# A change to a kernel

A Trainium2 kernel in raw Bass. Each change is traced through the code before it is run; then its result is given, and at the end why.

## The inputs

From the reference program:

~~~python
D_MODEL = 1024
BATCH = 1
SEQ = 512
DEPTH = 1
HEAD_DIM = 64
N_ATTN_HEADS = 8
ATTN_WIDTH = N_ATTN_HEADS * HEAD_DIM
N_CONV_GROUPS = 8
CONV_WIDTH = D_MODEL - ATTN_WIDTH
CONV_K = 3
IN_WIDTH = 3 * ATTN_WIDTH + 3 * CONV_WIDTH
DILATED_BRANCHES = ((128, 1), (512, 4), (2048, 16))
MAX_HALF = max(w // 2 for w, _ in DILATED_BRANCHES)
Q_BLOCK = 128
N_EXPERTS = 32
TOP_K = 4
D_FF = D_MODEL
SWIGLU_ALPHA = 1.702
SWIGLU_LIMIT = 7.0
EXPERT_BLOCK = 256
RMS_EPS = 1e-5
NEG_INF = -1e30
kernel_name = "hybrid_dilated_attn_shortconv_moe_encoder"
_drawn_inputs = setup_inputs
def setup_inputs(seed: int = 0) -> dict:
    key = jax.random.key(seed)
    ks = jax.random.split(key, 16)
    f32 = jnp.float32
    def gain(k, n):
        return jnp.ones((DEPTH, n), f32) + 0.02 * jax.random.normal(k, (DEPTH, n), f32)
    return {
        "x": jax.random.normal(ks[0], (BATCH, SEQ, D_MODEL), f32),
        "mix_norm_g": gain(ks[1], D_MODEL),
        "w_in": jax.random.normal(ks[2], (DEPTH, D_MODEL, IN_WIDTH), f32) * D_MODEL ** -0.5,
        "conv_w": jax.random.normal(ks[3], (DEPTH, CONV_K, CONV_WIDTH), f32) * CONV_K ** -0.5,
        "attn_out_norm_g": gain(ks[4], ATTN_WIDTH),
        "conv_out_norm_g": gain(ks[5], CONV_WIDTH),
        "w_out": jax.random.normal(ks[6], (DEPTH, D_MODEL, D_MODEL), f32) * D_MODEL ** -0.5,
        "ffn_norm_g": gain(ks[7], D_MODEL),
        "w_router": jax.random.normal(ks[8], (DEPTH, D_MODEL, N_EXPERTS), f32) * D_MODEL ** -0.5,
        "b_router": 0.01 * jax.random.normal(ks[9], (DEPTH, N_EXPERTS), f32),
        "w_gate_up": jax.random.normal(ks[10], (DEPTH, N_EXPERTS, D_MODEL, 2 * D_FF), f32) * D_MODEL ** -0.5,
        "b_gate_up": 0.01 * jax.random.normal(ks[11], (DEPTH, N_EXPERTS, 2 * D_FF), f32),
        "w_down": jax.random.normal(ks[12], (DEPTH, N_EXPERTS, D_FF, D_MODEL), f32) * D_FF ** -0.5,
        "b_down": 0.01 * jax.random.normal(ks[13], (DEPTH, N_EXPERTS, D_MODEL), f32),
        "final_norm_g": jnp.ones((D_MODEL,), f32) + 0.02 * jax.random.normal(ks[14], (D_MODEL,), f32),
    }
def setup_inputs(seed=0):
    import zlib
    import numpy as np
    out = dict(_drawn_inputs(seed))
    spreads = {}
    factors = {'b_gate_up': 8.0, 'b_down': 8.0, 'final_norm_g': 2.873}
    for name, (base, spread) in spreads.items():
        noise = np.random.default_rng([zlib.crc32(name.encode()), seed]).standard_normal(out[name].shape)
        drawn = base * np.exp(spread * noise) if base else spread * noise
        out[name] = __import__('jax').numpy.asarray(drawn.astype(out[name].dtype))
    for name, factor in factors.items():
        out[name] = (out[name] * factor).astype(out[name].dtype)
    return out
~~~

## The kernel

This version passes the check below. Parts that the changes do not touch are left out, as marked.

~~~python
from contextlib import ExitStack
import math
import concourse.bass as bass
from concourse import mybir
P = 128
F32 = mybir.dt.float32
F32R = mybir.dt.float32r
I32 = mybir.dt.int32
U32 = mybir.dt.uint32
ALU = mybir.AluOpType
ACT = mybir.ActivationFunctionType
AX = mybir.AxisListType
SEQ, D_MODEL = 512, 1024
TT = SEQ // P
KD = D_MODEL // P
HEADS, HEAD_DIM = 8, 64
# ... lines 17 to 20 left out
E, TOPK = 32, 4
# ... lines 22 to 26 left out
RAW = 12
GU_CHUNKS = D_MODEL // P
DN_CHUNKS = D_FF // (2 * P)
JOB = GU_CHUNKS + DN_CHUNKS
IN_FLIGHT = 3
BODY = 1
TURNS = BODY * JOB // RAW
FIRST = 2
TILE = 96
GROUP = 32
GROUPS = TILE // GROUP
ENGINES = 16
RUN = TILE // ENGINES
QUARTER = D_MODEL // 4
COLS = P // GROUP
ROUNDS = -(-SEQ // TILE)
PLACES = (ROUNDS + 1) * E
ROWS = TILE * PLACES
NONE = 65535
# ... lines 46 to 56 left out
def build(nc, x, mix_norm_g, w_in, conv_w, attn_out_norm_g, conv_out_norm_g, w_out, ffn_norm_g,
          w_router, b_router, w_gate_up, b_gate_up, w_down, b_down, final_norm_g, out):
    chunks = front_chunks()
    N_IN = len(chunks)
    N_FRONT = N_IN + D_MODEL // (2 * P)
    tiles_of = [TT if c[0] == "v" else 2 for c in chunks]
    first_tile = [sum(tiles_of[:i]) for i in range(N_IN + 1)]
    xn_rows = nc.dram_tensor("xn_rows", (SEQ, D_MODEL), F32, kind="Internal").ap()
    lists = nc.dram_tensor("lists", (ROWS, 2), U32, kind="Internal").ap()
    sum_rows = nc.dram_tensor("sum_rows", (SEQ, D_MODEL), F32, kind="Internal").ap()
    ctx = ExitStack()
    def sb(name, shape, dt=F32):
        return ctx.enter_context(nc.sbuf_tensor(name, shape, dt))
    def sem(name):
        return ctx.enter_context(nc.semaphore(name))
    def overlay(offset, *tensors):
        with ExitStack() as c:
            if offset:
                c.enter_context(nc.sbuf_tensor(f"before_{tensors[0][0]}", [P, offset // 4], F32))
            got = [c.enter_context(nc.sbuf_tensor(n, s, d)) for n, s, d in tensors]
        return got if len(got) > 1 else got[0]
    with ctx:
        raw01 = sb("raw01", [P, RAW_FRONT, CHUNK])
# ... lines 80 to 85 stand in the diff
        g_merge = sb("g_merge", [P, KD])
        g_ffn = sb("g_ffn", [P, KD])
        conv_c = sb("conv_c", [P, 3, NC_])
        stats = sb("stats", [P, 64])
        ss_x, std_x, rstd_x = (stats[:, TT * i:TT * i + TT] for i in range(3))
# ... lines 91 to 93 left out
        ss_s = sb("ss_s", [P, TT, KD])
        max_s = sb("max_s", [P, HEADS * TT])
        neg_max = sb("neg_max", [P, HEADS * TT])
        den = sb("den", [P, HEADS * TT])
        rden = sb("rden", [P, HEADS * TT])
        ones = sb("ones", [P, P])
        gather_list = sb("gather_list", [P, 4], U32)
# ... lines 101 to 106 stand in the diff
        K, W = 1024, 896
        merged = overlay(0, ("merged", [P, KD, SEQ], F32))
        sq_x = overlay(0, ("sq_x", [P, D_MODEL], F32))
        xnT_hi, xnT_lo = overlay(16 * K, ("xnT_hi", [P, KD, SEQ], F32R), ("xnT_lo", [P, KD, SEQ], F32R))
        qk_hi, qk_lo = overlay(48 * K, ("qk_hi", [P, 2, 2, SEQ], F32R), ("qk_lo", [P, 2, 2, SEQ], F32R))
        v_sb = overlay(64 * K, ("v_sb", [P, TT, AW], F32))
        x_sb = overlay(64 * K, ("x_sb", [P, TT, D_MODEL], F32))
        probs, pT = overlay(80 * K, ("probs", [P, TT, SEQ], F32), ("pT", [P, 2, TT, SEQ], F32))
        diff, step4, step16, seen, seen_b, seen_c = overlay(
            80 * K, ("diff", [P, W], I32), ("step4", [P, W], I32), ("step16", [P, W], I32),
            ("seen", [P, W], F32), ("seen_b", [P, W], F32), ("seen_c", [P, W], F32))
        absd, log_m, bias_h, gb_sb, gc_sb, u_sb, z_sb, sq_sb, tap = overlay(
            104 * K, ("absd", [P, W], F32), ("log_m", [P, W], F32), ("bias_h", [P, 2, W], F32),
            ("gb_sb", [P, SEQ], F32), ("gc_sb", [P, SEQ], F32), ("u_sb", [P, 2, SEQ], F32),
            ("z_sb", [P, SEQ + 2], F32), ("sq_sb", [P, 2, SEQ], F32), ("tap", [P, SEQ], F32))
        mT_hi, mT_lo = overlay(16 * K, ("mT_hi", [P, KD, SEQ], F32R), ("mT_lo", [P, KD, SEQ], F32R))
        x1 = overlay(48 * K, ("x1", [P, TT, D_MODEL], F32))
# ... lines 124 to 130 stand in the diff
         iota_e, turn_f, part_i, part_f, before, cnt_f, token, token_1) = overlay(
            92 * K, ("logits", [P, TT, E], F32), ("top_v", [P, TT, 8], F32), ("top_i", [P, TT, 8], U32),
            ("top_f", [P, TT, TOPK], F32), ("gexp", [P, TT, TOPK], F32), ("gsum", [P, 2, TT], F32),
            ("chosen", [P, TT, TOPK, E], F32), ("mask", [P, TT, E], F32), ("rank", [P, TT, E], F32),
            ("dest_f", [P, TT * TOPK], F32), ("dest", [P, TT * TOPK], U32),
            ("entry", [P, TT * TOPK, 2], U32), ("iota_e", [P, E], F32), ("turn_f", [P, TT * TOPK], F32),
            ("part_i", [P, TT * TOPK], I32), ("part_f", [P, TT * TOPK], F32),
            ("before", [P, P], F32), ("cnt_f", [P, 4], F32),
            ("token", [P, TT], F32), ("token_1", [P, TT], F32))
# ... lines 140 to 146 stand in the diff
        y_out, raw_c, raw_d = overlay(64 * K, ("y_out", [P, D_MODEL], F32), ("raw_c", [P, 2, CHUNK], F32),
                                      ("raw_d", [P, 1, CHUNK], F32))
        b_dn, b_row, b_gu, raw_a, raw_e = overlay(98 * K, ("b_dn", [P, 2 * D_FF], F32), ("b_row", [P, 2, QUARTER], F32),
                                     ("b_gu", [P, 2, QUARTER], F32), ("raw_a", [P, 2, CHUNK], F32),
                                     ("raw_e", [P, 1, CHUNK], F32))
        g_fin_row = overlay(92 * K, ("g_fin_row", [P, D_MODEL], F32))
        with ExitStack() as expert_banks:
            gu_bank = expert_banks.enter_context(nc.psum_tensor("gu_bank", [P, GROUPS, 512], F32))
        bank = [ctx.enter_context(nc.psum_tensor(f"bank{i}", [P, 512], F32)) for i in range(8)]
# ... lines 156 to 184 left out
        router_ready = sem("router_ready")
# ... lines 186 to 193 left out
        pick_1_ready, places_1_ready, list_1_ready = sem("pick_1_ready"), sem("places_1_ready"), sem("list_1_ready")
        entry_made, entry_ready = sem("entry_made"), sem("entry_ready")
        extra_ready = sem("extra_ready")
        lists_emptied, lists_ready, lists_held = sem("lists_emptied"), sem("lists_ready"), sem("lists_held")
        b_gu_loaded, b_dn_loaded = sem("b_gu_loaded"), sem("b_dn_loaded")
        b_gu_spread, b_dn_spread = sem("b_gu_spread"), sem("b_dn_spread")
        w_loaded = [sem(f"w_loaded{i}") for i in range(RAW)]
# ... lines 201 to 207 stand in the diff
        y_taken, y_ready = sem("y_taken"), sem("y_ready")
        scatter_list_loaded, y_stored = sem("scatter_list_loaded"), sem("y_stored")
        g_fin_loaded = sem("g_fin_loaded")
        sum_loaded = [sem(f"sum_loaded{t}") for t in range(TT)]
        ss_f_ready, var_f_ready, std_f_ready = sem("ss_f_ready"), sem("var_f_ready"), sem("std_f_ready")
        rstd_f_ready, out_ready, out_stored = sem("rstd_f_ready"), sem("out_ready"), sem("out_stored")
        def raw_slot(m):
            for ring in (raw01, raw_a, raw_d, raw_b, raw_e, raw_c):
                if m < ring.shape[1]:
                    return ring[:, m, :]
                m -= ring.shape[1]
        def gu_chunk(n, i):
            return i if n == 0 else n * JOB - DN_CHUNKS + i
        def dn_chunk(n, i):
            return n * JOB + 2 * GU_CHUNKS + i
# ... lines 223 to 226 left out
        assert BODY * JOB == TURNS * RAW
        def expert(j):
            return j % E if isinstance(j, int) else j & (E - 1)
        def round_(j):
            return j // E if isinstance(j, int) else j >> (E.bit_length() - 1)
        def fixed(eng, value):
            return value if isinstance(value, int) else eng.snap(eng.to_reg(value))
        def job_no(eng, n, b):
            return fixed(eng, later(n, b, BODY))
        def turns_of(eng, b):
            return [fixed(eng, later(16 * (turn + 1), b, 16 * TURNS)) for turn in range(TURNS + 2)]
# ... lines 238 to 247 left out
        def bodies(eng):
            eng.wait_ge(extra_ready, 1)
            extra = eng.value_load(extra_sb[0:1, 0:1], min_val=0, max_val=ROUNDS - 1)
            jobs = extra * E + (E - FIRST + BODY - 1)
# ... lines 252 to 259 left out
        block = ctx.enter_context(nc.Block())
        @block.sync
        def _(sp):
            for t in range(TT):
                sp.dma_start(x_sb[:, t, :], x[0, t * P:(t + 1) * P, :]).then_inc(x_loaded[t], 16)
            w_in_v = w_in[0].rearrange("(k p) n -> p k n", p=P)
            for s in range(N_FRONT):
                if s >= RAW_FRONT:
                    sp.wait_ge(front_hi, s - RAW_FRONT + 1)
                    sp.wait_ge(front_lo, s - RAW_FRONT + 1)
                slot = raw01[:, s % RAW_FRONT, :]
                for n in range(2):
                    if s < N_IN:
                        c = chunks[s][1 + n]
                        src = w_in_v[:, :, c * P:(c + 1) * P]
                        dst = slot.rearrange("p (k two n) -> p k two n", k=KD, two=2)[:, :, n, :]
                    else:
                        c = 2 * (s - N_IN) + n
                        src, dst = w_out[0, c * P:(c + 1) * P, :], slot[:, n * D_MODEL:(n + 1) * D_MODEL]
# ... lines 279 to 285 stand in the diff
                             w_down[0, e].rearrange("(p i h) n -> i p (h n)", p=P, i=DN_CHUNKS)[i])\
                  .then_inc(w_loaded[m % RAW], 16)
            def wait_slot(m, b, turns):
                used = fixed(sp, later(m - (RAW - 1), b, BODY * JOB)) if m >= RAW else 0
                if m >= RAW:
                    sp.wait_ge(w_used, used)
                    return
                if m < RAW_FRONT:
                    s = N_IN + m
                    sp.wait_ge(front_hi, s + 1)
                    sp.wait_ge(front_lo, s + 1)
                elif m == RAW_FRONT:
                    sp.wait_ge(conv_ready, NC_)
                    sp.wait_ge(sq_attn_summed, NA)
                    sp.wait_ge(sq_conv_summed, NC_)
                    sp.wait_ge(scores_taken, HEADS * TT)
                elif m == RAW_FRONT + 2:
                    sp.wait_ge(lists_emptied, 16)
                elif m == RAW_FRONT + 3:
                    wait_used(sp, N_FRONT - 1)
                elif m == RAW_FRONT + 5:
                    sp.wait_ge(ss_1_ready, TT)
                elif m == RAW_FRONT + 6:
                    sp.wait_ge(router_ready, TT)
            def job(n, b=0):
                j, turns = job_no(sp, n, b), turns_of(sp, b)
                e, before_e = fixed(sp, expert(j)), fixed(sp, expert(j - 1))
                for i in range(GU_CHUNKS):
# ... lines 314 to 327 left out
            sp.wait_ge(extra_ready, 1)
            sp.wait_ge(lists_ready, 16 * TT * TOPK)
            sp.dma_start(g_fin_row[:, :], final_norm_g.partition_broadcast(P)).then_inc(g_fin_loaded, 16)
            stored, used = (fixed(sp, later(FIRST * n, count, BODY * n)) for n in (16, JOB))
            sp.wait_ge(y_stored, stored)
            sp.wait_ge(w_used, used)
            for t in range(TT):
                sp.dma_start(raw01[:, t, 0:D_MODEL], sum_rows[t * P:(t + 1) * P, :]).then_inc(sum_loaded[t], 16)
            for t in range(TT):
                sp.wait_ge(out_ready, t + 1)
                sp.dma_start(out[0, t * P:(t + 1) * P, :], raw01[:, t, 0:D_MODEL]).then_inc(out_stored, 16)
            sp.wait_ge(out_stored, 16 * TT)
        @block.gpsimd
        def _(pool):
# ... lines 342 to 348 left out
            pool.memset(ident[:, :], 0.0).then_inc(ident_cleared, 1)
# ... lines 350 to 359 left out
            for m in range(2, len(BRANCHES) + 1):
                made(pool.tensor_scalar(seen_b[:, :], seen[:, :], float(m), math.log(m) * inv,
                                        ALU.is_equal, ALU.mult))
                pool.tensor_tensor(log_m[:, :], log_m[:, :], seen_b[:, :], ALU.add).then_inc(log_m_made, 1)
# ... lines 364 to 380 left out
            for dst, src in per_p:
                pool.dma_start(dst, src, allow_slow_non_contiguous=True).then_inc(params_loaded, 16)
            def convolve(c):
                dst = merged[:, NA + c, :]
                pool.wait_ge(proj_taken, conv_tile(CONV_DONE[c]) + 1)
                made(pool.tensor_tensor(z_sb[:, 1:SEQ + 1], gc_sb[:, :], u_sb[:, c % 2, :], ALU.mult))
                made(pool.tensor_scalar(dst, z_sb[:, 0:SEQ], conv_c[:, 0, c:c + 1], None, ALU.mult))
                for i in (1, 2):
                    made(pool.tensor_scalar(tap[:, :], z_sb[:, i:SEQ + i], conv_c[:, i, c:c + 1], None, ALU.mult))
                    made(pool.tensor_tensor(dst, dst, tap[:, :], ALU.add))
                pool.tensor_tensor(dst, dst, gb_sb[:, :], ALU.mult).then_inc(conv_ready, 1)
# ... lines 392 to 404 left out
            made(pool.memset(empty[:, :], NONE))
            pool.dma_start(lists.rearrange("(p r) c -> p (r c)", p=P), empty[:, :]).then_inc(lists_emptied, 16)
            pool.iota(iota_e[:, :], pattern=[[1, E]], base=0, channel_multiplier=0,
                      allow_small_or_imprecise_dtypes=True).then_inc(consts_made, 1)
            pool.iota(token[:, :], pattern=[[P, TT]], base=-NONE, channel_multiplier=1,
# ... lines 410 to 412 left out
                               pattern=[[1, P]], channel_multiplier=-1).then_inc(consts_made, 1)
            made(pool.memset(entry[:, :, :], 0))
            pool.iota(entry[:, :, 0].bitcast(I32), pattern=[[P, TT], [0, TOPK]], base=0, channel_multiplier=1)\
                .then_inc(entry_made, 1)
# ... lines 417 to 443 stand in the diff
                pool.wait_ge(x1_stored, 16 * TT)
                pool.wait_ge(lists_ready, 16 * TT * TOPK)
                pool.indirect_dma_start(out=sum_rows, in_=y_out[0:TILE, :], in_offset=None,
                                        out_offset=bass.IndirectOffsetOnAxis(ap=scatter_list[0:TILE, 0:1], axis=0),
                                        bounds_check=last_token, oob_is_err=False,
                                        compute_op=ALU.add).then_inc(y_stored, 16)
# ... lines 450 to 452 left out
            def take_scatter_list(j, at):
                if not (isinstance(j, int) and j == 0):
                    pool.wait_ge(y_stored, j * 16)
                take_list(scatter_list, 2, at, scatter_list_loaded)
            pool.wait_ge(x_got_cleared, 1)
            pool.wait_ge(xn_stored, 16 * TT)
            pool.wait_ge(list_1_ready, 1)
            gather_rows()
            last_place = pool.to_reg(ROWS - 1)
            pool.wait_ge(lists_emptied, 16)
            pool.wait_ge(entry_made, 1)
            pool.wait_ge(entry_ready, 1)
            for n in range(TT * TOPK):
                pool.indirect_dma_start(out=lists, out_offset=bass.IndirectOffsetOnAxis(ap=dest[:, n:n + 1], axis=0),
                                        in_=entry[:, n, :], in_offset=None, bounds_check=last_place,
# ... lines 468 to 474 stand in the diff
                if n > 1:
                    dn_loads = scatter(j - 2, lambda: fixed(pool, j * 16))
                else:
                    dn_loads = j * 16
                pool.wait_ge(b_dn_loaded, dn_loads)
                at = list_at(j - 1)
                spread_dn()
                take_scatter_list(j - 1, at)
# ... lines 483 to 487 left out
            end = fixed(pool, later(FIRST, count, BODY))
            dn_loads = fixed(pool, later(FIRST * 16, count, BODY * 16))
            at = scatter(end - 2, lambda: list_at(end - 1))
            pool.wait_ge(b_dn_loaded, dn_loads)
# ... lines 492 to 499 stand in the diff
                          allow_slow_non_contiguous=True).then_inc(g_mix_loaded, 16)
            act.wait_ge(ones_made, 1)
            act.activation(std_x[:, 0:1], ones[:, 0:1], ACT.Sqrt)
            for t in range(TT + 1):
# ... lines 504 to 524 left out
            for k in range(KD):
# ... lines 526 to 634 left out
            for t in range(TT):
                act.activation(xn[:, t, :], x1[:, t, :], ACT.Copy, scale=rstd_1[:, t:t + 1]).then_inc(xn_scaled, 1)
            act.wait_ge(gate_shift_ready, 1)
            act.activation(gexp[:, :, :], gexp[:, :, :], ACT.Exp).then_inc(gate_exp_ready, 1)
            for t in range(TT):
# ... lines 640 to 643 left out
                act.dma_start(xn_rows[t * P:(t + 1) * P, :], xn[:, t, :]).then_inc(xn_stored, 16)
            def turned(j, dst, bank_ready, ready):
                for g in range(2):
                    act.wait_ge(bank_ready, j * 2 + (g + 1))
                    act.activation(dst[:, g * TT:(g + 1) * TT, :].rearrange("p k n -> p (k n)"), bank[6 + g][:, 0:TT * TILE],
                                   ACT.Copy).then_inc(ready, 1)
# ... lines 650 to 654 left out
            def scale_y(j):
                act.wait_ge(scatter_list_loaded, j + 1)
                act.wait_ge(y_taken, j + 1)
                act.activation(y_out[0:TILE, :], y_out[0:TILE, :], ACT.Copy,
                               scale=scatter_list[0:TILE, 1:2].bitcast(F32)).then_inc(y_ready, 1)
            turned(0, xT, got_turned, xT_ready)
            sigmoid(0)
            def job(n, b=0):
                j = job_no(act, n, b)
                load_bias_gu(j)
# ... lines 665 to 673 stand in the diff
                for n in range(FIRST, FIRST + BODY):
                    job(n, b)
            end = fixed(act, later(FIRST, count, BODY))
            scale_y(end - 2)
            load_bias_dn(end - 1)
            scale_y(end - 1)
            act.activation(std_f[:, 0:1], ss_1[:, 0:1], ACT.Sqrt)
            for t in range(TT):
# ... lines 682 to 684 left out
                act.activation(y_out[:, :], raw01[:, t, 0:D_MODEL], ACT.Square, accum_out=ss_f[:, t:t + 1])\
# ... lines 686 to 689 left out
        def _(dve):
# ... lines 691 to 696 left out
            place, turned = absd[:, 0:GROUP], absd[:, GROUP:2 * GROUP]
            did(dve.memset(place[:, 0:1], 0.0))
            wide = 1
            while wide < GROUP:
                did(dve.tensor_scalar(place[:, wide:2 * wide], place[:, 0:wide], float(wide), None, ALU.add))
                wide *= 2
            did(dve.transpose(turned, place))
            dve.wait_ge(ident_cleared, 1)
            for q in range(P // GROUP):
                rows = slice(q * GROUP, (q + 1) * GROUP)
# ... lines 707 to 718 left out
            def near():
                dve.wait_ge(bits_ready, 3)
                dve.tensor_scalar(seen[:, :], absd[:, :], float(half[0]), None, ALU.is_le).then_inc(near_ready, 1)
# ... lines 722 to 724 left out
            def first_bias():
                dve.wait_ge(log_m_made, len(BRANCHES) - 1)
                dve.scalar_tensor_tensor(bias_h[:, 0, :], absd[:, :], -2.0 ** (-8.0 / HEADS) * HEAD_DIM ** 0.5,
                                         log_m[:, :], ALU.mult, ALU.add).then_inc(first_bias_ready, 1)
# ... lines 729 to 751 left out
            for k in range(KD):
                dve.wait_ge(xnT_hi_ready, k + 1)
                dve.scalar_tensor_tensor(xnT_lo[:, k, :], bank[k][:, :], g_mix[:, k:k + 1], xnT_hi[:, k, :],
                                         ALU.mult, ALU.subtract).then_inc(xnT_lo_ready, 1)
# ... lines 756 to 784 left out
            for h in range(HEADS):
# ... lines 786 to 807 left out
                for t in range(TT):
                    dve.tensor_scalar(probs[:, t, :], probs[:, t, :], rden[:, h * TT + t:h * TT + t + 1], None,
                                      ALU.mult).then_inc(probs_ready, 1)
# ... lines 811 to 820 left out
            def split_merged(k):
                dve.wait_ge(mT_hi_ready, k + 1)
                dve.scalar_tensor_tensor(mT_lo[:, k, :], merged[:, k, :], g_merge[:, k:k + 1], mT_hi[:, k, :],
                                         ALU.mult, ALU.subtract).then_inc(mT_lo_ready, 1)
# ... lines 825 to 831 left out
            dve.tensor_reduce(ss_g, bank[7][:, 0:TT * KD].rearrange("p (t g k) -> p t g k", t=TT, g=2),
                                  AX.X, ALU.add).then_inc(sums_taken, 1)
            dve.wait_ge(sums_taken, 1)
            dve.tensor_scalar(std_g, ss_g, 1.0 / AW, EPS, ALU.mult, ALU.add).then_inc(var_g_ready, 1)
# ... lines 836 to 839 left out
            for t in range(TT):
                for n in range(2):
                    dve.wait_ge(mix_ready, 2 * t + n + 1)
                    dst = x1[:, t, n * 512:(n + 1) * 512]
                    dve.scalar_tensor_tensor(dst, bank[2 * t + n][:, :], rstd_g[:, 2 * t:2 * t + 1], dst,
                                             ALU.mult, ALU.add).then_inc(mix_taken, 1)
# ... lines 846 to 849 left out
            def add_conv(t):
                for n in range(2):
# ... lines 852 to 854 left out
                    dve.scalar_tensor_tensor(dst, bank[2 * t + n][:, :], rstd_g[:, 2 * t + 1:2 * t + 2], dst,
                                             ALU.mult, ALU.add).then_inc(mix_taken, 1)
# ... lines 857 to 869 left out
            dve.tensor_scalar(std_1, ss_1, 1.0 / D_MODEL, EPS, ALU.mult, ALU.add).then_inc(var_1_ready, 1)
# ... lines 871 to 874 left out
            for t in range(TT):
                dve.wait_ge(router_ready, t + 1)
                did(dve.scalar_tensor_tensor(logits[:, t, :], bank[2 * t][:, 0:E], rstd_1[:, t:t + 1], b_r[:, :],
                                             ALU.mult, ALU.add))
                did(dve.max(top_v[:, t, :], logits[:, t, :]))
                did(dve.max_index(top_i[:, t, :], top_v[:, t, :], logits[:, t, :]))
                did(dve.tensor_copy(top_f[:, t, :], top_i[:, t, 0:TOPK]))
                did(dve.tensor_tensor(chosen[:, t, :, :], iota_e[:, :].unsqueeze(1).to_broadcast([P, TOPK, E]),
                                      top_f[:, t, :].unsqueeze(2).to_broadcast([P, TOPK, E]), ALU.is_equal))
                dve.tensor_reduce(mask[:, t, :], chosen[:, t, :, :].rearrange("p k e -> p e k"), AX.X, ALU.add)\
                   .then_inc(mask_ready, 1)
            dve.tensor_tensor(gexp[:, :, :], top_v[:, :, 0:TOPK], top_v[:, :, 0:1].to_broadcast([P, TT, TOPK]),
                              ALU.subtract).then_inc(gate_shift_ready, 1)
            def gain_xn(t):
                dve.wait_ge(xn_scaled, t + 1)
                dve.tensor_tensor(xn[:, t, :], xn[:, t, :], g_ffn_row[:, :], ALU.mult).then_inc(xn_dve_ready, 1)
# ... lines 891 to 894 left out
            did(dve.tensor_copy(rank[:, :, :], bank[1][:, 0:TT * E].rearrange("p (t e) -> p t e", t=TT)))
            dve.wait_ge(iota_n_made, 1)
            for t in range(TT):
                dve.tensor_scalar(pick[:, t, :], iota_n[:, :], rank[:, t, 0:1], mask[:, t, 0:1],
                                  ALU.is_equal, ALU.mult).then_inc(pick_ready, 1)
# ... lines 900 to 913 stand in the diff
                did(dve.scalar_tensor_tensor(turn_f[:, :], dest_f[:, :], float(r * TILE), turn_f[:, :],
                                             ALU.is_ge, ALU.add))
            did(dve.tensor_copy(part_i[:, :], dest_f[:, :]))
            did(dve.tensor_scalar(part_i[:, :], part_i[:, :], ENGINES.bit_length() - 1, None, ALU.arith_shift_right))
            did(dve.tensor_copy(part_f[:, :], part_i[:, :]))
            did(dve.scalar_tensor_tensor(dest_f[:, :], dest_f[:, :], float(RUN * PLACES),
                                         top_f[:, :, :].rearrange("p t k -> p (t k)"), ALU.mult, ALU.add))
            did(dve.scalar_tensor_tensor(dest_f[:, :], part_f[:, :], float((1 - RUN * ENGINES) * PLACES), dest_f[:, :],
                                         ALU.mult, ALU.add))
            did(dve.scalar_tensor_tensor(dest_f[:, :], turn_f[:, :], float(E - RUN * PLACES), dest_f[:, :],
                                         ALU.mult, ALU.add))
            did(dve.tensor_copy(dest[:, :], dest_f[:, :]))
            dve.wait_ge(gate_exp_ready, 1)
            did(dve.tensor_reduce(gsum[:, 0, :], gexp[:, :, :], AX.X, ALU.add))
            did(dve.reciprocal(gsum[:, 1, :], gsum[:, 0, :]))
            dve.wait_ge(entry_made, 1)
            for t in range(TT):
                ins = dve.tensor_scalar(entry[:, t * TOPK:(t + 1) * TOPK, 1].bitcast(F32), gexp[:, t, :],
                                        gsum[:, 1, t:t + 1], None, ALU.mult)
            ins.then_inc(entry_ready, 1)
            dve.wait_ge(counts_ready, 1)
            did(dve.tensor_reduce(cnt_f[:, 0:1], bank[5][:, 0:E], AX.X, ALU.max))
            did(dve.tensor_scalar(cnt_f[:, 1:2], cnt_f[:, 0:1], float(TILE), None, ALU.is_gt))
            for r in range(2, ROUNDS):
                did(dve.scalar_tensor_tensor(cnt_f[:, 1:2], cnt_f[:, 0:1], float(r * TILE), cnt_f[:, 1:2],
                                             ALU.is_gt, ALU.add))
            dve.tensor_copy(extra_sb[:, :], cnt_f[:, 1:2]).then_inc(extra_ready, 1)
            def spread_gu():
                dve.stream_shuffle(b_gu[:, :, :], b_row[:, :, :], [0] * GROUP).then_inc(b_gu_spread, 1)
            def clamp(j, used):
# ... lines 944 to 949 left out
                gate_b, lin_b = (b_gu[:, n, :].unsqueeze(1).to_broadcast([P, GROUPS, QUARTER]) for n in range(2))
                dve.tensor_tensor(gate_in[:, :, :], gu_bank[:, :, 0:QUARTER], gate_b, ALU.add)
                dve.tensor_tensor(lin_in[:, :, :], gu_bank[:, :, QUARTER:2 * QUARTER], lin_b, ALU.add)\
                   .then_inc(gu_taken, 1)
                dve.wait_ge(gu_taken, j + 1)
# ... lines 955 to 960 stand in the diff
                dve.scalar_tensor_tensor(lin_in[:, :, :], lin_in[:, :, :], 1.0, gate_in[:, :, :],
                                         ALU.add, ALU.mult)\
                   .then_inc(lin_gated, 1)
                dve.wait_ge(lin_gated, j + 1)
                dve.wait_ge(sig_ready, j + 1)
                dve.tensor_tensor(lin_in[:, :, :], lin_in[:, :, :], sig_in[:, :, :], ALU.mult).then_inc(act_ready, 1)
            def turn_act(j, used):
# ... lines 968 to 970 left out
                dve.transpose(aT[:, :, :].rearrange("p k (r t) -> p k r t", r=GROUPS),
                              lin_in[:, :, :].rearrange("p r (f k) -> p k r f", k=KD)).then_inc(aT_ready, 1)
            def take_y(j, used):
# ... lines 974 to 977 left out
                places = [(bank[4], 0), (bank[4], QUARTER), (bank[5], 0)]
                dve.tensor_tensor(y_out[0:TILE, 0:512], bank[4][0:TILE, :], b_dn[0:TILE, 0:512], ALU.add)
                dve.tensor_tensor(y_out[0:TILE, 512:768], bank[5][0:TILE, 0:QUARTER],
                                  b_dn[0:TILE, 512:768], ALU.add)
                for g, (bank_, col) in enumerate(places):
                    ins = dve.tensor_tensor(y_out[g * GROUP:(g + 1) * GROUP, 768:1024], bank_[TILE:P, col:col + QUARTER],
                                            b_dn[TILE:P, 768:1024], ALU.add)
                ins.then_inc(y_taken, 1)
# ... lines 986 to 991 stand in the diff
                j = job_no(dve, n, b)
                gu_loads = fixed(dve, j * 16 + 16)
# ... lines 994 to 1000 stand in the diff
            job(1)
            count = bodies(dve)
            with dve.Fori(0, count) as b:
                for n in range(FIRST, FIRST + BODY):
                    job(n, b)
            end = fixed(dve, later(FIRST, count, BODY))
            take_y(end - 1, later(FIRST * JOB, count, BODY * JOB))
            dve.wait_ge(g_fin_loaded, 16)
            for t in range(TT):
                dve.wait_ge(ss_f_ready, t + 1)
                dve.tensor_scalar(std_f[:, t:t + 1], ss_f[:, t:t + 1], 1.0 / D_MODEL, EPS, ALU.mult, ALU.add)\
# ... lines 1012 to 1015 left out
                row = raw01[:, t, 0:D_MODEL]
                dve.scalar_tensor_tensor(row, row, rstd_f[:, t:t + 1], g_fin_row[:, :], ALU.mult, ALU.mult)\
                   .then_inc(out_ready, 1)
        @block.tensor
        def _(pe):
# ... lines 1021 to 1024 left out
            for t in range(TT):
                if t == 0:
                    pe.wait_ge(ident_made, P // GROUP)
                pe.wait_ge(x_scaled, t + 1)
                for k in range(KD):
                    ins = pe.transpose(bank[k][:, t * P:(t + 1) * P], x_sb[:, t, k * P:(k + 1) * P], ident[:, :])
# ... lines 1031 to 1077 left out
            for h in range(HEADS):
                s = 3 + h
                rows, pair = slice(HEAD_DIM * (h % 2), HEAD_DIM * (h % 2) + HEAD_DIM), h // 2 % 2
                pe.wait_ge(proj_taken, first_tile[[0, 3, 5, 7][h // 2]] + 2)
                for t in range(TT):
# ... lines 1083 to 1086 left out
                    product(bank[2 + t % 2][:, :], qk_hi[rows, pair, 0, q], qk_lo[rows, pair, 0, q],
                            qk_hi[rows, pair, 1, :], qk_lo[rows, pair, 1, :], True, True).then_inc(scores_ready, 1)
# ... lines 1089 to 1126 left out
            for half in range(2):
# ... lines 1128 to 1130 left out
                for c in range(2):
# ... lines 1132 to 1136 left out
                    for t in range(TT):
                        for n in range(2):
# ... lines 1139 to 1147 left out
                            for i in range(2):
                                k, q, cols = 4 * half + 2 * c + i, slice(t * P, (t + 1) * P), \
                                    slice(i * D_MODEL + n * 512, i * D_MODEL + (n + 1) * 512)
# ... lines 1151 to 1164 left out
            for t in range(TT):
                pe.wait_ge(mask_ready, t + 1)
                ins = pe.matmul(bank[1][:, t * E:(t + 1) * E], before[:, :], mask[:, t, :], start=t == 0, stop=t == TT - 1)
                if t < TT - 1:
                    pe.matmul(bank[1][:, (t + 1) * E:TT * E], ones[:, :],
                              mask[:, t, :].unsqueeze(1).to_broadcast([P, TT - 1 - t, E]), start=False, stop=False)
                else:
                    ins.then_inc(rank_ready, 1)
            for t in range(TT):
                ins = pe.matmul(bank[5][:, 0:E], ones[:, :], mask[:, t, :], start=t == 0, stop=t == TT - 1)
            ins.then_inc(counts_ready, 1)
            pe.wait_ge(router_ready, TT)
            for t in range(TT):
                pe.wait_ge(pick_ready, t + 1)
                if t < 2:
                    pe.wait_ge(xn_dve_ready, t + 1)
# ... lines 1181 to 1207 stand in the diff
                first, last = i == 0, i == GU_CHUNKS - 1
                w = w.rearrange("p (two q n) -> p q two n", two=2, q=COLS)
                for r in range(GROUPS):
                    for c in range(COLS):
                        ins = pe.matmul(gu_bank[c * GROUP:(c + 1) * GROUP, r, :], xT[:, i, r * GROUP:(r + 1) * GROUP],
                                        w[:, c], start=first, stop=last)
                ins.then_inc(w_used, 1)
            def down(m, i, loads):
                pe.wait_ge(w_loaded[m % RAW], loads)
                w = raw_slot(m % RAW)
                for h in range(2):
                    k = 2 * i + h
                    first, last = k == 0, k == KD - 1
                    for r in range(GROUPS):
                        bank_, cols = bank[4 + r // 2], slice(r % 2 * QUARTER, (r % 2 + 1) * QUARTER)
                        at = h * D_MODEL + r * QUARTER
                        for c in range(GROUPS):
                            pe.matmul(bank_[c * GROUP:(c + 1) * GROUP, cols], aT[:, k, c * GROUP:(c + 1) * GROUP],
                                      w[:, at:at + QUARTER], start=first and r % 2 == 0, stop=last and r > 0)
                        at = h * D_MODEL + GROUPS * QUARTER
                        ins = pe.matmul(bank_[TILE:P, cols], aT[:, k, r * GROUP:(r + 1) * GROUP],
                                        w[:, at:at + QUARTER], start=first and r % 2 == 0, stop=last and r > 0)
                ins.then_inc(w_used, 1)
# ... lines 1231 to 1246 stand in the diff
                    m = dn_chunk(n - 1, i)
                    down(m, i, turns[m // RAW])
            job(1)
            count = bodies(pe)
            with pe.Fori(0, count) as b:
                for n in range(FIRST, FIRST + BODY):
                    job(n, b)
            end, turns = fixed(pe, later(FIRST, count, BODY)), turns_of(pe, count)
            pe.wait_ge(y_taken, end - 1)
            pe.wait_ge(aT_ready, end)
            for i in range(DN_CHUNKS):
                m = last_dn_chunk(i)
                down(m, i, turns[m // RAW])
_INS = ['x', 'mix_norm_g', 'w_in', 'conv_w', 'attn_out_norm_g', 'conv_out_norm_g', 'w_out', 'ffn_norm_g',
        'w_router', 'b_router', 'w_gate_up', 'b_gate_up', 'w_down', 'b_down', 'final_norm_g']
_OUTS = [((1, SEQ, D_MODEL), 'float32')]
# ... lines 1263 to 1279 left out
~~~

## The check

Each version is built for the chip and then run in the instruction-level simulator with its race detector on. The run must end, and the outputs must be finite and agree with the reference within bounds. A version can fail by a data race, a semaphore race, a deadlock, NaN or inf, wrong values, a read of memory that it has not written, or a refusal by the build. The simulator fills memory that was never written with NaN and refuses most reads of bytes that still belong to an earlier tile.

## Change 1, to the kernel above

~~~diff
--- before.py
+++ after.py
@@ -80,6 +80,10 @@
         with ExitStack() as front_only:
             hi01 = front_only.enter_context(nc.sbuf_tensor("hi01", [P, SPLIT_FRONT, CHUNK], F32R))
             lo01 = front_only.enter_context(nc.sbuf_tensor("lo01", [P, SPLIT_FRONT, CHUNK], F32R))
+        with ExitStack() as loop_only:
+            list_q = loop_only.enter_context(nc.sbuf_tensor("list_q", [P, GROUPS, PLACES, 2], U32))
+            rows_q = loop_only.enter_context(nc.sbuf_tensor("rows_q", [P, GROUPS, PLACES], U32))
+            pick_1 = loop_only.enter_context(nc.sbuf_tensor("pick_1", [P, TT, GROUPS, P], F32))
         raw_g = sb("raw_g", [P, 2 * SPLIT_FRONT, CHUNK])
         ident = sb("ident", [P, P])
         g_mix = sb("g_mix", [P, KD])
@@ -101,6 +105,7 @@
         scatter_list = sb("scatter_list", [P, 4], U32)
         lists_sb = sb("lists_sb", [P, 2 * PLACES], U32)
         extra_sb = sb("extra_sb", [P, 1], I32)
+        quarter_of = sb("quarter_of", [P, 2])
         g_ffn_row = sb("g_ffn_row", [P, D_MODEL])
         w_r = sb("w_r", [P, KD, E])
         b_r = sb("b_r", [P, E])
@@ -124,7 +129,7 @@
         x1T = overlay(64 * K, ("x1T", [P, KD, SEQ], F32))
         xn = x1
         sq_x1 = overlay(126 * K, ("sq_x1", [P, D_MODEL], F32))
-        pick_1, chosen_p = overlay(64 * K, ("pick_1", [P, TT, TILE], F32), ("chosen_p", [P, TT, TOPK, E], F32))
+        chosen_p = overlay(64 * K, ("chosen_p", [P, TT, TOPK, E], F32))
         pick, iota_n = overlay(28 * K, ("pick", [P, TT, TILE], F32), ("iota_n", [P, TILE], F32))
         empty = overlay(88 * K, ("empty", [P, ROWS // P * 2], U32))
         (logits, top_v, top_i, top_f, gexp, gsum, chosen, mask, rank, dest_f, dest, entry,
@@ -140,7 +145,7 @@
         raw_b = overlay(32 * K, ("raw_b", [P, 2, CHUNK], F32))
         raw_f = overlay(0, ("raw_f", [P, 2, CHUNK], F32))
         xT, aT, x_got = overlay(16 * K, ("xT", [P, KD, TILE], F32), ("aT", [P, KD, TILE], F32),
-                                ("x_got", [P, D_MODEL], F32))
+                                ("x_got", [P, GROUPS, QUARTER], F32))
         gate_in, lin_in, sig_in = overlay(
             48 * K, ("gate_in", [P, GROUPS, QUARTER], F32), ("lin_in", [P, GROUPS, QUARTER], F32),
             ("sig_in", [P, GROUPS, QUARTER], F32))
@@ -201,7 +206,8 @@
         w_used = sem("w_used")
         gather_list_loaded, x_gathered = sem("gather_list_loaded"), sem("x_gathered")
         x_got_cleared = sem("x_got_cleared")
-        got_turned, xT_ready = sem("got_turned"), sem("xT_ready")
+        got_turned, xT_ready, x_turned = sem("got_turned"), sem("xT_ready"), sem("x_turned")
+        quarters_made, rows_q_made = sem("quarters_made"), sem("rows_q_made")
         gu_taken, gate_clamped, lin_clamped = sem("gu_taken"), sem("gate_clamped"), sem("lin_clamped")
         sig_ready, lin_gated, act_ready = sem("sig_ready"), sem("lin_gated"), sem("act_ready")
         aT_ready, b_row_cleared = sem("aT_ready"), sem("b_row_cleared")
@@ -279,7 +285,7 @@
                     sp.dma_start(dst, src).then_inc(first_loaded[n] if s == 0 else front_loaded[s % RAW_FRONT], 16)
             def load_gu(e, i, m, b, turns):
                 wait_slot(m, b, turns)
-                sp.dma_start(raw_slot(m % RAW), w_gate_up[0, e, i * P:(i + 1) * P, :]).then_inc(w_loaded[m % RAW], 16)
+                sp.dma_start(raw_slot(m % RAW), w_gate_up[0, e].rearrange("(p i) n -> i p n", i=GU_CHUNKS)[i]).then_inc(w_loaded[m % RAW], 16)
             def load_dn(e, i, m, b, turns):
                 wait_slot(m, b, turns)
                 sp.dma_start(raw_slot(m % RAW),
@@ -417,27 +423,38 @@
             wait_used(pool, N_FRONT - 1)
             pool.iota(iota_n[:, :], pattern=[[1, ENGINES], [ENGINES, RUN]], base=0, channel_multiplier=0,
                       allow_small_or_imprecise_dtypes=True).then_inc(iota_n_made, 1)
-            pool.memset(x_got[:, :], 0.0).then_inc(x_got_cleared, 1)
+            pool.memset(x_got[:, :, :], 0.0).then_inc(x_got_cleared, 1)
+            pool.wait_ge(x_got_cleared, 1)
+            for c in range(COLS):
+                rows = slice(c * GROUP, (c + 1) * GROUP)
+                pool.memset(quarter_of[rows, 0:1], float(c)).then_inc(quarters_made, 1)
+                pool.wait_ge(quarters_made, 2 * c + 1)
+                pool.memset(quarter_of[rows, 1:2], float(COLS * NONE + c)).then_inc(quarters_made, 1)
+                pool.wait_ge(quarters_made, 2 * c + 2)
             for t in range(2, TT):
                 pool.wait_ge(xn_scaled, t + 1)
                 pool.tensor_tensor(xn[:, t, :], xn[:, t, :], g_ffn_row[:, :], ALU.mult).then_inc(xn_pool_ready, 1)
             last_token = pool.to_reg(SEQ - 1)
+            last_quarter = pool.to_reg(COLS * SEQ - 1)
+            xn_quarters = xn_rows.rearrange("s (c n) -> (s c) n", c=COLS)
             def list_at(j):
                 return fixed(pool, j * 2)
             def take_list(dst, words, at, done):
                 pool.tensor_copy(dst[0:TILE, 0:words], lists_sb[0:TILE, bass.ds(at, words)]).then_inc(done, 1)
             def gather(j):
-                at, taken, turned = list_at(j), fixed(pool, j - 1), fixed(pool, j * 2)
-                pool.wait_ge(x_gathered, j * 16 - 16)
-                take_list(gather_list, 1, at, gather_list_loaded)
+                at, taken, turned = fixed(pool, j), fixed(pool, j - 1), fixed(pool, j - 1)
+                pool.wait_ge(x_gathered, j * 16 * GROUPS - 16 * GROUPS)
+                pool.tensor_copy(gather_list[:, 0:GROUPS].unsqueeze(2), rows_q[:, :, bass.ds(at, 1)])\
+                    .then_inc(gather_list_loaded, 1)
                 pool.wait_ge(xn_stored, 16 * TT)
                 pool.wait_ge(gather_list_loaded, taken)
-                pool.wait_ge(got_turned, turned)
+                pool.wait_ge(x_turned, turned)
                 gather_rows()
             def gather_rows():
-                pool.indirect_dma_start(out=x_got[0:TILE, :], out_offset=None, in_=xn_rows,
-                                        in_offset=bass.IndirectOffsetOnAxis(ap=gather_list[0:TILE, 0:1], axis=0),
-                                        bounds_check=last_token, oob_is_err=False).then_inc(x_gathered, 16)
+                for r in range(GROUPS):
+                    pool.indirect_dma_start(out=x_got[:, r, :], out_offset=None, in_=xn_quarters,
+                                            in_offset=bass.IndirectOffsetOnAxis(ap=gather_list[:, r:r + 1], axis=0),
+                                            bounds_check=last_quarter, oob_is_err=False).then_inc(x_gathered, 16)
             def scatter(j, after):
                 pool.wait_ge(y_ready, fixed(pool, j + 1))
                 then = after()
@@ -468,7 +485,14 @@
                                         oob_is_err=False).then_inc(lists_ready, 16)
             pool.wait_ge(lists_ready, 16 * TT * TOPK)
             pool.dma_start(lists_sb[0:TILE, :], lists.rearrange("(s j) c -> s (j c)", s=TILE)).then_inc(lists_held, 16)
-            pool.wait_ge(lists_held, 16)
+            for c in range(COLS):
+                pool.dma_start(list_q[c * GROUP:(c + 1) * GROUP, :, :, :].rearrange("t r j w -> t r (j w)"),
+                               lists.rearrange("(r t j) w -> t r (j w)", r=GROUPS, t=GROUP)).then_inc(lists_held, 16)
+            pool.wait_ge(lists_held, 16 * (1 + COLS))
+            pool.wait_ge(quarters_made, 2 * COLS)
+            pool.tensor_scalar(rows_q[:, :, :], list_q[:, :, :, 0], float(COLS), quarter_of[:, 0:1], ALU.mult, ALU.add)\
+                .then_inc(rows_q_made, 1)
+            pool.wait_ge(rows_q_made, 1)
             def job(n, b=0):
                 j = job_no(pool, n, b)
                 gather(j + 1)
@@ -492,8 +516,9 @@
             take_scatter_list(end - 1, at)
             spread_dn()
             stored = scatter(end - 1, lambda: fixed(pool, end * 16))
+            gathered = fixed(pool, end * 16 * GROUPS)
             pool.wait_ge(y_stored, stored)
-            pool.wait_ge(x_gathered, stored)
+            pool.wait_ge(x_gathered, gathered)
         @block.scalar
         def _(act):
             act.dma_start(g_mix[:, :], mix_norm_g[0].rearrange("(k p) -> p k", p=P),
@@ -665,9 +690,7 @@
                 if n > 1:
                     scale_y(j - 2)
                     load_bias_dn(j - 1)
-                turned(j + 1, xT, got_turned, xT_ready)
                 sigmoid(j)
-            turned(1, xT, got_turned, xT_ready)
             job(1)
             count = bodies(act)
             with act.Fori(0, count) as b:
@@ -900,14 +923,17 @@
             gain_xn(1)
             dve.tensor_tensor(token_1[:, :], token[:, :], mask[:, :, 1], ALU.mult).then_inc(pick_1_ready, 1)
             for t in range(TT):
-                dve.tensor_scalar(pick_1[:, t, :], iota_n[:, :], rank[:, t, 1:2], None,
+                dve.tensor_scalar(pick_1[:, t, :, :].rearrange("p r (c t) -> p r c t", c=COLS),
+                                  iota_n[:, :].rearrange("p (r t) -> p r t", r=GROUPS).unsqueeze(2)
+                                  .to_broadcast([P, GROUPS, COLS, GROUP]), rank[:, t, 1:2], None,
                                   ALU.is_equal).then_inc(pick_1_ready, 1)
             for t in range(TT):
                 did(dve.tensor_tensor(chosen_p[:, t, :, :], chosen[:, t, :, :],
                                       rank[:, t, :].unsqueeze(1).to_broadcast([P, TOPK, E]), ALU.mult))
             dve.wait_ge(places_1_ready, 1)
-            dve.tensor_scalar(gather_list[0:TILE, 0:1], bank[4][0:TILE, 0:1], float(NONE), None, ALU.add)\
-               .then_inc(list_1_ready, 1)
+            dve.wait_ge(quarters_made, 2 * COLS)
+            dve.tensor_scalar(gather_list[:, 0:GROUPS], bank[4][:, 0:GROUPS], float(COLS), quarter_of[:, 1:2],
+                              ALU.mult, ALU.add).then_inc(list_1_ready, 1)
             did(dve.tensor_reduce(dest_f[:, :], chosen_p[:, :, :, :].rearrange("p t k e -> p (t k) e"), AX.X, ALU.add))
             did(dve.tensor_scalar(turn_f[:, :], dest_f[:, :], float(TILE), None, ALU.is_ge))
             for r in range(2, ROUNDS):
@@ -955,6 +981,10 @@
                 dve.tensor_scalar(gate_in[:, :, :], gate_in[:, :, :], LIMIT, None, ALU.min).then_inc(gate_clamped, 1)
                 dve.tensor_scalar(lin_in[:, :, :], lin_in[:, :, :], LIMIT, -LIMIT, ALU.min, ALU.max)\
                    .then_inc(lin_clamped, 1)
+            def turn_got(j, gathered):
+                dve.wait_ge(x_gathered, gathered)
+                dve.transpose(xT[:, :, :].rearrange("p k (r t) -> p k r t", r=GROUPS),
+                              x_got[:, :, :].rearrange("p r (f k) -> p k r f", k=KD)).then_inc(x_turned, 1)
             def gate(j):
                 dve.wait_ge(gate_clamped, j + 1)
                 dve.wait_ge(lin_clamped, j + 1)
@@ -986,6 +1016,7 @@
             dve.wait_ge(b_gu_loaded, 16)
             spread_gu()
             clamp(0, GU_CHUNKS)
+            turn_got(1, 16 * GROUPS)
             gate(0)
             turn_act(0, 0)
             def job(n, b=0):
@@ -994,7 +1025,9 @@
                 dve.wait_ge(b_gu_loaded, gu_loads)
                 done = fixed(dve, later(dn_chunk(n - 1, DN_CHUNKS - 1) + 1, b, BODY * JOB))
                 spread_gu()
+                gathered = fixed(dve, j * 16 * GROUPS + 16 * GROUPS)
                 clamp(j, later(gu_chunk(n, GU_CHUNKS - 1) + 1, b, BODY * JOB))
+                turn_got(j + 1, gathered)
                 gate(j)
                 turn_act(j, done)
                 take_y(j - 1, done)
@@ -1181,27 +1214,18 @@
                 else:
                     pe.wait_ge(xn_pool_ready, t - 1)
                 for k in range(KD):
-                    ins = pe.matmul(bank[6 + k // TT][:, (k % TT) * TILE:(k % TT + 1) * TILE], xn[:, t, k * P:(k + 1) * P],
+                    ins = pe.matmul(bank[6 + k // TT][:, (k % TT) * TILE:(k % TT + 1) * TILE], xn[:, t, :].rearrange("s (p k) -> s k p", k=KD)[:, k],
                                     pick[:, t, :], start=t == 0 and k % TT == 0,
                                     stop=t == TT - 1 and k % TT == TT - 1)
                     if t == TT - 1 and k % TT == TT - 1:
                         ins.then_inc(got_turned, 1)
                 if t == 1:
                     pe.wait_ge(pick_1_ready, 1 + TT)
-                    for u in range(TT):
-                        ins = pe.matmul(bank[4][0:TILE, 0:1], pick_1[:, u, :], token_1[:, u:u + 1], start=u == 0,
-                                        stop=u == TT - 1)
+                    for r in range(GROUPS):
+                        for u in range(TT):
+                            ins = pe.matmul(bank[4][:, r:r + 1], pick_1[:, u, r], token_1[:, u:u + 1],
+                                            start=u == 0, stop=u == TT - 1)
                     ins.then_inc(places_1_ready, 1)
-            def transpose_got(j):
-                pe.wait_ge(x_gathered, j * 16)
-                turn(x_got, got_turned)
-            def turn(src, done):
-                for g in range(2):
-                    for k in range(TT):
-                        ins = pe.transpose(bank[6 + g][:, k * TILE:(k + 1) * TILE],
-                                           src[0:TILE, (g * TT + k) * P:(g * TT + k + 1) * P],
-                                           ident[0:TILE, 0:TILE])
-                    ins.then_inc(done, 1)
             def gate_up(m, i, loads):
                 pe.wait_ge(w_loaded[m % RAW], loads)
                 w = raw_slot(m % RAW)
@@ -1231,16 +1255,14 @@
             pe.wait_ge(xT_ready, 2)
             for i in range(GU_CHUNKS):
                 gate_up(i, i, 16)
-            transpose_got(1)
             def job(n, b=0):
                 j, turns = job_no(pe, n, b), turns_of(pe, b)
                 pe.wait_ge(gu_taken, j)
-                pe.wait_ge(xT_ready, j * 2 + 2)
+                pe.wait_ge(x_turned, j)
                 for i in range(GU_CHUNKS):
                     m = gu_chunk(n, i)
                     gate_up(m, i, turns[m // RAW])
                 pe.wait_ge(aT_ready, j)
-                transpose_got(j + 1)
                 if n > 1:
                     pe.wait_ge(y_taken, j - 1)
                 for i in range(DN_CHUNKS):
~~~

### Trace

1. Hunks in order.
 - `list_q`, `rows_q` and a wider `pick_1` are laid where `hi01`/`lo01` were; `raw_g` covers the same bytes.
 - `quarter_of [P,2]` is added. `pick_1` leaves 64K, so `chosen_p` starts there. `x_got` becomes [P,3,256].
 - Semaphores `x_turned`, `quarters_made` and `rows_q_made` are added.
 - `load_gu` rows become `(p i)`.
 - Pool: `quarter_of` memsets; `gather` reads `rows_q` and issues three DMAs per job; four extra `lists_held` DMAs; `rows_q` computed; final wait is `end*48`.
 - ACT: `turned(1)` and `turned(j+1)` are removed.
 - DVE: 4-D `pick_1`, three-column `gather_list`, and `turn_got`.
 - PE: strided `xn` operand, 3x4 places matmuls into bank 4, `transpose_got` removed, wait on `x_turned`.

2. Space. ROUNDS = ceil(512/96) = 6 and PLACES = 7*32 = 224. `list_q` is 3*224*2*4 = 5376 bytes, `rows_q` 2688, `pick_1` 4*3*128*4 = 6144: 14208 in all. `hi01`+`lo01` and `raw_g` are each 2*SPLIT_FRONT*8192, at least 16384. The new tensors stay inside `raw_g`. Does the weight ring use `raw_g`? `raw_slot` walks `(raw01, raw_a, raw_d, raw_b, raw_e, raw_c)`, which omits it, and 8 slots beside `raw01` make 12 with RAW_FRONT 4. Net growth comes from `quarter_of` alone.

3. Can `pick_1` or `list_q` overwrite a live `hi01`? DVE writes `pick_1` after it has waited `mix_ready` for every output tile and after the rank matmuls. The PE products that read the splits finished before those increments, and PE waited for the ACT and DVE split writes. `list_q` and `rows_q` are written by Pool after `entry_ready`, which DVE raises later still.

4. Feature order. `x_got[c*32+t, r, n]` holds feature c*256+n of place r*32+t. With n = 8f+k, the 32x32 block transpose puts it at partition c*32+f, slice k, column r*32+t. The feature is 8(32c+f)+k = 8p+k. `rearrange("(p i) n -> i p n", i=8)[i]` gives row 8p+i. Job 0 uses `"s (p k) -> s k p"[:, k]`, column 8p+k. All three agree. The AP shape matches that of `turn_act`. The transposes stay within 32x32 blocks, as the Trainium skill's Vector engine page describes.

5. First gather list. `iota_n` at index 6e+q is e+16q, the place order used for `dest`. `pick_1` at (r, c*32+t) tests `iota_n[r*32+t]`; both sides are [P,3,4,32]. Bank 4 at [c*32+t, r] becomes token-65535, or 0 if empty. Times 4 plus 262140+c gives 4*token+c, or 262140+c for none, all below 2^24. The latter exceeds 2047 and is skipped. DVE waits `quarters_made` 8, which is two increments for each of four c.

6. Three groups share bank 4. Does `start` for r=1 spoil column 0? The PSUM page says `first_mm` clears bits but not data, and each group is finished before the next opens. Column 0 keeps its sum, since r=1 writes only column 1. DVE reads after `places_1_ready` on the last matmul. The router's bank-4 values were consumed before DVE raised `pick_1_ready`.

7. Later lists. `lists` row s*224+j with s = 32r+t matches `"(r t j) w -> t r (j w)"`. Five DMAs raise `lists_held` to 80 and Pool waits 80. Pool's scalar op reads u32 words, multiplies by 4 and adds a float [P,1]: exact at these sizes, with no PSUM operand. Pool waits `rows_q_made` before any `gather(j)`. The dynamic index is j into 224 places; with at most 192 jobs the last prefetch is column 192, in bounds. That column is all NONE.

8. `x_gathered`. The first `gather_rows` reaches 48; `turn_got(1, 48)` meets it. Job 1: `gather(2)` waits 48, copies the list (`gather_list_loaded` 1, wait 1), waits `x_turned` 1 and issues; the sum is 96. DVE waits 1*48+48 = 96. Job 10: `gather(11)` waits 480 and `x_turned` 10; DVE waits 528. End: sets for jobs 1 to `end`, 48*end, equal to the final wait. Could a partial count from the three unordered DMAs pass a wait? The next set is issued only after the previous full 48 was met, so every threshold is the total of all issued. That respects the DMA page's warning about shared semaphores.

9. Who wrote `x_got` before skipped rows are read? `memset(x_got[:, :, :], 0.0)` covers 128x768 and Pool waits for `x_got_cleared`. Overwriting between jobs is held by `x_turned`. The region moves from 4 KiB to 3 KiB inside the old bytes; `pick` at 28K is clear of it.

10. `xT`. `turn_got(j+1)` follows `clamp(j, used)`, with `used` the count after the last gate-up chunk: 8 for job 0, then 12n+4. The wait itself is in left-out lines, but `clamp` reads `gu_bank`, which needs those matmuls complete, and its argument is that count. The adds after it wait on `gu_taken`. PE waits `x_turned >= j` before `gate_up` of job j: `turn_got(1)` gives 1. The ACT write of job 0's `xT` precedes PE's reads through `xT_ready` 2.

11. Orders lost with ACT's `turned(j+1)`. It had placed `sigmoid(j)` after `aT_ready` j, protecting `sig_in`. Is that now open? `sigmoid(j)` needs `gate_clamped` j+1, which DVE raises after `turn_act(j-1)`, a reader of the `lin_in` product that consumed `sig_in`. `scale_y(j-2)` still waits `y_taken`, and `load_bias_dn` follows it. `load_bias_gu(j)` follows `sigmoid(j-1)`, after DVE's shuffle of that job. The waits inside the bias loaders are left out, so nothing further is claimed there.

12. Deadlock check at j=3. DVE `turn_got(4)` needs Pool's `gather(4)`, at the head of Pool job 3. That needs Pool job 2: `scatter(0)` on `y_ready` 1 from ACT's `scale_y(0)`, which waits `y_taken` 1 from DVE job 1, and the bias load in ACT job 2 after `scale_y(0)`. `gather(4)` needs `x_turned` 3, from DVE job 2. None needs DVE job 3. At the start, `turn_got(1)` needs `list_1_ready` and `xn_stored`, both from earlier work. Banks 6 and 7 have no loop users left.

13. The PE strided stationary reads along the free dimension only: 128 columns at step 8 from `xn`. `xn_quarters` is a contiguous [2048,256] view and each index column has 128 rows. The bound of 2047 fits.

14. Weighing. No printed line yields a fault. The riskiest new access is the DVE write of `xT` while PE may still read it, closed by `clamp(j, later(gu_chunk(n, GU_CHUNKS - 1) + 1, ...))` ahead of `turn_got`. Next is `pick_1` over the split buffers, closed by DVE's `mix_ready` waits. What remains is an unseen ordering in the left-out bias loaders, or a builder rule. The forecast is a pass.

Verdict before the run: it passes the check (chance of passing: 82 in 100).

### Result

The version passed the check. It also gave the right result on a Trainium2 chip.

## Why change 1 passed

A near version failed with a data race:

~~~text
RaceCondition: Single-core race (core 0)
WRITE(pick_1) without proper synchronization with prior op WRITE(raw_c) that updates w_loaded10 to 16, but this WRITE only waited on w_loaded10 >= 0. The prior op is SDMA packets on HWDGE queue of SP (qSPDynamicHW) engines 0,1,2,3,4,5,6,7,8,9,10,11,12,13,14,15 (#46 on engine 0).
Prior Instruction I-138 :  SP DMACopy wait:S[router_ready]>=4 out=[dt.float32@raw_c_set:[[4096, 128], [1, 2048]]] in=[dt.float32@in_w_gate_up_dram_set+2101248:[[16384, 128], [1, 2048]]] queue=qSPDynamicHW mode=Copy oob_is_err=True cce_op=AluOpType.bypass single_packet=False ant_dge_precooked=True  update:S[w_loaded10]+=16
[cut]
~~~

From that version to this one:

~~~diff
--- before.py
+++ after.py
@@ -84,4 +84,5 @@
             list_q = loop_only.enter_context(nc.sbuf_tensor("list_q", [P, GROUPS, PLACES, 2], U32))
             rows_q = loop_only.enter_context(nc.sbuf_tensor("rows_q", [P, GROUPS, PLACES], U32))
+            pick_1 = loop_only.enter_context(nc.sbuf_tensor("pick_1", [P, TT, GROUPS, P], F32))
         raw_g = sb("raw_g", [P, 2 * SPLIT_FRONT, CHUNK])
         ident = sb("ident", [P, P])
@@ -129,5 +130,5 @@
         xn = x1
         sq_x1 = overlay(126 * K, ("sq_x1", [P, D_MODEL], F32))
-        pick_1, chosen_p = overlay(64 * K, ("pick_1", [P, TT, GROUPS, P], F32), ("chosen_p", [P, TT, TOPK, E], F32))
+        chosen_p = overlay(64 * K, ("chosen_p", [P, TT, TOPK, E], F32))
         pick, iota_n = overlay(28 * K, ("pick", [P, TT, TILE], F32), ("iota_n", [P, TILE], F32))
         empty = overlay(88 * K, ("empty", [P, ROWS // P * 2], U32))
@@ -1224,5 +1225,5 @@
                         for u in range(TT):
                             ins = pe.matmul(bank[4][:, r:r + 1], pick_1[:, u, r], token_1[:, u:u + 1],
-                                            start=r == 0 and u == 0, stop=u == TT - 1)
+                                            start=u == 0, stop=u == TT - 1)
                     ins.then_inc(places_1_ready, 1)
             def gate_up(m, i, loads):
~~~

`pick_1` is the tensor whose address decides the race. It is `[P, TT, GROUPS, P]`, 4·3·128·4 = 6144 bytes. At `overlay(64 * K, ...)`, as in the near version, it spans bytes 65536 to 71680. `raw_c` follows the 4096-byte `y_out` there and begins at 69632, so 2048 bytes overlap.

`raw_slot` gives slot 10 to `raw_c`. The load there waits only for `router_ready` at 4. DVE writes `pick_1` later with no wait on `w_loaded10`. The message names that pair: I-138 writing `raw_c`, then `WRITE(pick_1)`, which "only waited on w_loaded10 >= 0".

The line that prevents it is `pick_1 = loop_only.enter_context(...)`, over the dead `hi01`/`lo01`, in bytes that `raw_slot` never returns. `chosen_p` alone, 2048 bytes, ends at 67584, inside `y_out`. The kernel before the change was safe at 64K because its `pick_1` and `chosen_p` took 1536 + 2048 = 3584 bytes, under 4096.

The rule comes from code and message: a scratch overlay must not overlap a ring slot when neither the slot's load waits for the scratch nor the scratch for that load and its use.

The trace in hindsight. The forecast was right. Steps 2 and 3 decided the race: they place `pick_1` off the weight ring and over spent splits. The trace never compared the old address with `raw_c`, and step 14 ranked `xT` riskiest.
Step 10 is false in "The adds after it wait on `gu_taken`": the second add raises `gu_taken`, and the wait for j + 1 stands after both adds.
Step 3 and step 14 rest partly on left-out lines: the printed `mix_ready` waits reach 8, and those in `add_conv` are not shown. Step 11 rests on the unprinted body of `sigmoid`, and step 10 on the unprinted wait in `clamp`. The passing run reports no race at these places, which settles those doubts in the simulator; the chip run gave right values.

To carry over. When scratch in a shared overlay grows, add up its end in bytes and compare it with every ring slot over that range, then find the wait that slot's first load makes on the scratch's users.
